# A change to a kernel

A Trainium2 kernel in raw Bass. Each change is traced through the code before it is run; then its result is given, and at the end why.

## The inputs

From the reference program:

~~~python
D_MODEL = 2048
BATCH = 1
SEQ = 256
DEPTH = 1
CHUNK = 64
EPS = 1e-6
RW_HEADS = 16
RW_HEAD_DIM = 64
RW_WIDTH = RW_HEADS * RW_HEAD_DIM
RW_DECAY_RANK = 64
RW_ICL_RANK = 64
RW_GATE_RANK = 160
RW_GN_EPS = 64e-5
RW_SPLITS = (RW_WIDTH, RW_WIDTH, RW_WIDTH, RW_DECAY_RANK, RW_ICL_RANK, RW_GATE_RANK)
RW_IN = 3 * RW_WIDTH + RW_DECAY_RANK + RW_ICL_RANK + RW_GATE_RANK
SA_HEADS = 16
SA_HEAD_DIM = 64
SA_WIDTH = SA_HEADS * SA_HEAD_DIM
SA_SCALE = SA_HEAD_DIM ** -0.5
KV_RANK = 256
IDX_HEADS = 8
IDX_DIM = 64
IDX_SCALE = (IDX_HEADS * IDX_DIM) ** -0.5
TOPK_MAX = 256
Q_BLOCK = 128
REL_BUCKETS = 32
REL_MAX_DIST = 1024
N_BRANCHES = 2
IN_SPLITS = (RW_IN, SA_WIDTH, KV_RANK, IDX_HEADS * IDX_DIM, IDX_DIM, IDX_HEADS, N_BRANCHES * D_MODEL)
IN_TOTAL = RW_IN + SA_WIDTH + KV_RANK + IDX_HEADS * IDX_DIM + IDX_DIM + IDX_HEADS + N_BRANCHES * D_MODEL
PEER_HEADS = 8
PEER_KEYS = 128
PEER_EXPERTS = PEER_KEYS * PEER_KEYS
PEER_QDIM = 256
PEER_HALF = PEER_QDIM // 2
def setup_inputs(seed=0):
    out = dict(first_inputs(seed))
    for name, value in second_inputs(seed + 1).items():
        if name != "x":
            out[name + "_2"] = value
    return out
def setup_inputs(seed=0):
    import zlib
    import numpy as np
    out = dict(_drawn_inputs(seed))
    spreads = {}
    factors = {'ln_x_w': 2.918,
     'kv_norm_g': 3.665,
     'a_out_norm_w_2': 4.53,
     'kv_norm_w_2': 4.888,
     'kv_f_bias_2': 2.699,
     'k_norm_w_2': 8.0,
     'b_norm_w_2': 4.749,
     'b_q_norm_w_2': 8.0,
     'b_out_norm_w_2': 6.084}
    for name, (base, spread) in spreads.items():
        noise = np.random.default_rng([zlib.crc32(name.encode()), seed]).standard_normal(out[name].shape)
        drawn = base * np.exp(spread * noise) if base else spread * noise
        out[name] = __import__('jax').numpy.asarray(drawn.astype(out[name].dtype))
    for name, factor in factors.items():
        out[name] = (out[name] * factor).astype(out[name].dtype)
    return out
~~~

## The kernel

This version passes the check below. Parts that the changes do not touch are left out, as marked.

~~~python
import math
import numpy as np
P = 128
T = 256
NT = T // P
D = 2048
KC = D // P
UNIT = 2048
SLOTS = 4
EPS = 1e-6
NEG = -1e30
TAKEN = -2e30
# ... lines 13 to 24 left out
C_IW = C_KV + 256
C_IK = C_IW + 8
PW = C_KV + 512
SA_SCALE = 64 ** -0.5
IDX_SCALE = (8 * 64) ** -0.5
TOPK = 64
PK = 128
PH = 8
PT = 16
HH = 16
LEV = 7
FSCALE = 128 ** -0.5
STREAM = [("w_in", 19), ("br_b", 2), ("br_a", 2), ("w_out", 4), ("wq", 4), ("u_b", 16), ("u_a", 16), ("v", 32),
          ("a_in", 16), ("a_out", 4), ("kv", 8), ("b_in", 8), ("b_out", 4)]
GROUP = {}
_g = 0
for _n, _k in STREAM:
    GROUP[_n] = _g
    _g += _k
GROUPS = _g
HK = PK // 2
LEAD = 6
def v_expert(p):
    if p < LEAD:
        return False, p
    if p >= 2 * HK - LEAD:
# ... lines 51 to 56 stand in the diff
    large = exact + (np.log(np.maximum(n, 1).astype(np.float32) / np.float32(exact))
                     / np.float32(math.log(1024 / exact)) * np.float32(nb - exact)).astype(np.int32)
    return (rel > 0) * nb + np.where(n < exact, n, np.minimum(large, nb - 1))
def constants():
    u, t = np.meshgrid(np.arange(P), np.arange(P), indexing="ij")
    same = u // CH == t // CH
    f = lambda m: m.astype(np.float32)
    c = {}
    c["ident"] = f(u == t)
    c["strict"] = f(same & (u < t))
    c["incl"] = f(same & (u <= t))
    c["suffix"] = f(same & (u > t))
    c["chunk"] = f(np.arange(P)[:, None] // CH == np.arange(NCH)[None])
    c["iota"] = f(t)
    c["token"] = np.arange(P, 2 * P, dtype=np.float32)[:, None]
    c["anti"] = f(u + t == P - 1)
    c["tri"] = f(u <= t)
    c["ones"] = np.ones((P, P), np.float32)
    p, j, tt = np.meshgrid(np.arange(P), np.arange(8), np.arange(16), indexing="ij")
    c["unit_x"] = f(tt == 8 * (p // 64) + j).reshape(P, P)
    c["offm"] = f(same & (u % CH < 16) & (t % CH >= 16))
    c["blockm"] = f(u // 16 == t // 16)
    c["i2"] = f(np.arange(P)[:, None] % HD == np.arange(HD)[None])
    tg = np.arange(P)[::-1, None, None] + P * np.arange(NT)[None, :, None]
    s = np.arange(T)[None, None]
    c["limit"] = np.where(s // 64 <= tg // 64, 3e38, NEG).astype(np.float32).reshape(P, NT * T)
# ... lines 83 to 99 left out
def build(nc, dram, consts):
# ... lines 101 to 110 left out
    def S(name):
        if name not in sems:
            sems[name] = nc.alloc_semaphore(name)
        return sems[name]
    def older():
        kept = ("landed", "hi", "lo", "unit_used", "psum_free", "prev_in", "gate_out", "mb_out", "L_in", "T_out", "T_in", "X0_in")
# ... lines 117 to 132 left out
    PS = nc.alloc_psum_tensor("PS", (P, 8, 512), F32)
    lo_w = [over(f"lo_w{i}", (P, UNIT), F32R, bump[0] + i * UNIT * 4) for i in range(SLOTS)]
    ring = [sb(f"ring{i}", (P, UNIT)) for i in range(SLOTS)]
# ... lines 136 to 160 left out
    def stream(sp, name):
        g0, n = GROUP[name], dict(STREAM)[name]
# ... lines 163 to 165 left out
        with sp.Fori(g0, g0 + n) as g:
            for s in range(SLOTS):
                sp.wait_ge(S("unit_used"), g * SLOTS + s + 1)
                sp.dma_start(ring[s][:], wst[ds(g * SLOTS + SLOTS + s, 1)].rearrange("a p f -> p (a f)"))\
                    .then_inc(S(f"landed{s}"), 16)
    chunks = [0]
    HALF = UNIT // 2
    def split_hi(a, g, s):
        a.wait_ge(S(f"landed{s}"), g * 16 + 16)
        a.copy(hi_w[s][:, 0:HALF], ring[s][:, 0:HALF]).then_inc(S(f"hi{s}"), 1)
        a.copy(hi_w[s][:, HALF:UNIT], ring[s][:, HALF:UNIT]).then_inc(S(f"hi{s}"), 1)
    def split_lo(v, g, s):
        v.wait_ge(S(f"hi{s}"), g * 2 + 1)
        v.tensor_tensor(lo_w[s][:, 0:HALF], ring[s][:, 0:HALF], hi_w[s][:, 0:HALF].bitcast(F32), ALU.subtract)
        v.wait_ge(S(f"hi{s}"), g * 2 + 2)
        v.tensor_tensor(lo_w[s][:, HALF:UNIT], ring[s][:, HALF:UNIT], hi_w[s][:, HALF:UNIT].bitcast(F32), ALU.subtract)\
            .then_inc(S(f"lo{s}"), 1)
    def dense(t, name, n, kc, a_T, at=0):
        g0 = GROUP[name] + (at if kc == 16 else at // 2)
        n0 = chunks[0]
        def one(j, c, free):
# ... lines 187 to 189 left out
            for q in range(kc // 4):
                slot = q if kc == 16 else 2 * c + q
                g = j * 2 + (g0 + c) if kc == 16 else j + g0
                t.wait_ge(S(f"lo{slot}"), g + 1)
# ... lines 194 to 204 left out
        if n // 2 > 1:
            with t.Fori(1, n // 2) as j:
# ... lines 207 to 210 left out
    def begin(eng, split, name, kc, skip=0):
        for q in range(skip, kc // 4):
            split(eng, GROUP[name], q)
    def evac(eng, split, name, n, kc, tiles, f, at=0, first=True, last=True,
             before=None, after=None, ending=None, free=True, skip=0, lead=0):
        per = kc // 4
        u0 = GROUP[name] * SLOTS + at * per
# ... lines 218 to 240 left out
        if first:
            begin(eng, split, name, kc, skip)
        pairs = n // 2
        looped = pairs - 1 if last and n % 2 == 0 else pairs
        if looped > 1:
            with eng.Fori(0, looped) as j:
                one(j, 0)
                one(j, 1)
        elif looped == 1:
# ... lines 250 to 254 left out
        if n % 2:
            one(pairs, 0, not last)
    def to(dst, off=0):
# ... lines 258 to 333 left out
    UPK, TAIL = slice(0, 65), slice(96, P)
# ... lines 335 to 388 left out
    with nc.Block() as block:
        @block.sync
        def _(sp):
# ... lines 392 to 413 left out
            def gups(hf):
# ... lines 415 to 417 left out
                sp.dma_start(up[TAIL, 0, :], dram["gate_up"][P:P + 32, hf * HC:(hf + 1) * HC]).then_inc(S("gup_in"), 16)
# ... lines 419 to 454 left out
            for c in range(4):
                cs = slice(c * 512, (c + 1) * 512)
                sp.dma_start(x[:, :, cs], x_rows[:, :, cs]).then_inc(S(f"x_in{c}"), 16)
                sp.dma_start(ring[c][:], wst[c]).then_inc(S(f"landed{c}"), 16)
# ... lines 459 to 466 left out
            for u in range(LASTU):
                sp.wait_ge(S("unit_used"), u + 1)
                sp.dma_start(ring[u % SLOTS][:], wst[u + SLOTS]).then_inc(S(f"landed{u % SLOTS}"), 16)
# ... lines 470 to 504 left out
                if u in (74, 76, 80, 82):
                    gate_b((74, 76, 80, 82).index(u))
# ... lines 507 to 509 left out
                if u in (84, 85, 87, 89):
                    mix_back((84, 85, 87, 89).index(u))
            sp.wait_ge(S("x_back"), 16)
        @block.tensor
        def _(t):
            def quarter(u, g):
# ... lines 516 to 519 left out
                elif u < OUT:
# ... lines 521 to 526 left out
                if g == 0:
                    t.wait_ge(S(f"lo{slot}"), u // SLOTS + 1)
# ... lines 529 to 582 left out
            def index(tt):
                t.wait_ge(S("iq_T"), 1)
                t.wait_ge(S("vv_sb"), 2)
                if tt:
                    t.wait_ge(S("idx_relu"), 1)
                w = P * (tt + 1)
                for h in range(8):
                    r = slice(64 * (h % 2), 64 * (h % 2) + 64)
                    at = h // 2 * w
                    bk = (3 if tt and h % 2 == 0 else 5 + (1 - tt) * (h % 2)) + at // 512
                    m = nc.tensor.matmul(PS[:, bk, at % 512:at % 512 + w], iqT[r, h // 2, tt * P:(tt + 1) * P],
                                         ikT[r, 0:w], start=True, stop=True)
                m.then_inc(S("idx_ps"), 1)
# ... lines 596 to 703 left out
            def gates_up(n):
# ... lines 705 to 710 left out
                mm_(PS[:, b, :], zT[TAIL, 0, i, :], up[TAIL, 0, :], start=False, stop=True).then_inc(S("gt_ps"), 1)
            def first(n):
# ... lines 713 to 811 left out
            for u in range(LASTU):
# ... lines 813 to 827 left out
                if b in (11, 12):
                    index(b - 11)
# ... lines 830 to 839 left out
                for g in range(4):
# ... lines 841 to 846 left out
                    if (u, g) in TURN_AT:
                        turn_y(TURN_AT.index((u, g)))
# ... lines 849 to 865 left out
                    for n in due(u, g, 10.25):
                        first(n)
# ... lines 868 to 877 left out
        def _(a):
            hi = lambda u: split_hi(a, u // SLOTS, u % SLOTS)
# ... lines 880 to 978 left out
            hi(0)
            first_chunk(1)
            hi(1)
            hi(2)
            first_chunk(2)
            hi(3)
            first_chunk(3)
            first_squares(0)
            for U in range(1, LASTU + 1):
# ... lines 988 to 995 left out
                if q == 3 and u < WIN:
# ... lines 997 to 999 left out
                    elif m == 1:
                        a.wait_ge(S("bline_out"), 16)
                        arrive(m, iqr, "iq_in")
                    elif m <= 3:
                        arrive(m, qr[m - 2], "q_in")
                    elif m <= 10:
# ... lines 1006 to 1042 left out
                if u == 33:
# ... lines 1044 to 1046 left out
                    a.copy(zT[TAIL, 0], PS[TAIL, 4, 256:512].rearrange("p (t c) -> p t c", t=NT))
# ... lines 1048 to 1050 left out
                if 4 <= u + 3 < OUT + 5:
                    hi(u + 3)
# ... lines 1053 to 1071 left out
                for g in range(4):
# ... lines 1073 to 1100 left out
                    if (U, g) in TURN_AT:
                        turned_y(TURN_AT.index((U, g)))
# ... lines 1103 to 1172 left out
        def _(v):
            lo = lambda u: split_lo(v, u // SLOTS, u % SLOTS)
# ... lines 1175 to 1235 left out
            def shift(m, k):
# ... lines 1237 to 1244 left out
                elif k == 1:
# ... lines 1246 to 1423 left out
            for c in range(4):
                if c:
                    lo(c - 1)
# ... lines 1427 to 1436 left out
            for U in range(1, LASTU + 1):
# ... lines 1438 to 1462 left out
                elif WIN + 5 <= u < OUT and (u - WIN) % 2:
# ... lines 1464 to 1475 left out
                if u + 3 < OUT + 5:
                    lo(u + 3)
# ... lines 1478 to 1544 left out
    O0, N0 = GROUP["w_out"] * SLOTS, chunks[0]
# ... lines 1546 to 1549 left out
    with nc.Block() as block:
        @block.sync
        def _(sp):
            sp.dma_start(gcol[:], dram["norm_ffn_g"]).then_inc(S("wo_gain"), 16)
            for w in range(FIRST, LAST):
                sp.wait_ge(S("unit_used"), O0 + w + 1)
                sp.dma_start(ring[w % SLOTS][:], wst[O0 + w + SLOTS]).then_inc(S(f"landed{w % SLOTS}"), 16)
# ... lines 1557 to 1559 left out
        def _(t):
            def unit(w):
# ... lines 1562 to 1566 left out
                t.wait_ge(S(f"lo{q}"), (O0 + w) // SLOTS + 1)
# ... lines 1568 to 1589 left out
        def _(a):
            hi = lambda w: split_hi(a, (O0 + w) // SLOTS, w % SLOTS)
            for w in (5, 6):
                hi(w)
            for w in range(FIRST, LAST):
# ... lines 1595 to 1599 left out
                if w + SLOTS < LAST + 2:
                    hi(w + SLOTS)
        @block.vector
        def _(v):
            lo = lambda w: split_lo(v, (O0 + w) // SLOTS, w % SLOTS)
# ... lines 1605 to 1620 left out
            for w in (5, 6):
                lo(w)
            v.wait_ge(S("wo_gain"), 16)
            for w in range(FIRST, LAST):
# ... lines 1625 to 1628 left out
                if w + SLOTS < LAST + 2:
                    lo(w + SLOTS)
# ... lines 1631 to 1642 left out
    sc = x[:].rearrange("p t (k n) -> p t k n", n=PK)
# ... lines 1644 to 1665 left out
    AHEAD = 6
    act_b = R3[:].rearrange("p k t -> p (k t)").rearrange("p (s c) -> p s c", s=AHEAD)
    tab_b = both_x[:].rearrange("p a k t -> p (a k t)").bitcast(F32).rearrange("p (t i) -> p t i", i=HK)
    act_dram = scratch("act_dram", (HK, P, T))
    act_cells = bass.AP(act_dram.tensor, 0, [[1, HK * P * T], [1, 1]])
    raw, row_at, cell_at = (over(n, (P, PK), dt, small_at + 8192 + i * PK * 4)
                            for i, (n, dt) in enumerate((("raw", F32), ("row_at", U32), ("cell_at", U32))))
    weight = route[:, 1, 2].rearrange("p h k -> p (h k)")
    one, two = (route[:, 1, k].rearrange("p h k -> p (h k)") for k in range(2))
    rows = {"x0": x[:, 0, :], "h1": lanes(hot1), "h2": lanes(hot2), "g0": GG[:, 0:8, :].rearrange("p i t -> p (i t)")}
    x1 = x[:, 1, :]
    assert XQ == after_r3 + 2 * NT * D * 4
    xq = hot2.rearrange("p a q c -> p (a q c)")
    qjunk = over("qjunk", (P, D), F32, small_at)
    Q0, QN, QF = GROUP["wq"] * SLOTS, 16, 3
    qx_at = lambda i: (i // 4, slice(4 * (i % 4), 4 * (i % 4) + 4))
    XF = (5, 6, 7, 8, 9, 10, 11, 12)
    KEYS_T, KEYS_S = (8, 10, 12), (9, 11, 13)
    fgain = hot1.rearrange("p a q c -> p (a q c)")
    junk = hot2.rearrange("p a q c -> p (a q c)")
    W0, A0 = GROUP["u_b"] * SLOTS, GROUP["a_in"] * SLOTS
    EARLY = 3
    tile = lambda tt: slice(tt * P, (tt + 1) * P)
    NB, NB0 = T // 8, P // 8
    ROUTED, STEADY = 37, 36
    AT = [40 * KC + 364 * j // NB for j in range(NB)]
    AT_UNIT = [at // KC for at in AT]
    at_unit = lambda i: [j for j in range(NB) if AT_UNIT[j] == i]
# ... lines 1694 to 1700 stand in the diff
    adds_v = lambda p: list(range(ADDS_U + ADDS_V * min(p, SPAN_V) // SPAN_V, ADDS_U + ADDS_V * min(p + 1, SPAN_V) // SPAN_V))
    add_tick = {s: i for i in range(HK) for s in adds_u(i)} | {s: HK + p for p in range(VB) for s in adds_v(p)}
    G0_FROM, X0_UNTIL = ADDS_U + 12, PK - 16
    row_of, row_turn, row_before, last = {}, {}, {}, {"x0": -1, "h1": -1, "h2": -1}
    turns = {n: 0 for n in rows}
    for s in range(PK):
        if s == G0_FROM:
            last["g0"] = -1
        if s == X0_UNTIL:
            x0_done = last.pop("x0")
        n = min(last, key=lambda k: (last[k], k != "x0", k))
        turns[n] += 1
        row_of[s], row_turn[s], row_before[s], last[n] = n, turns[n], last[n], s
    fetch_tick = {s: add_tick[row_before[s]] + 1 if row_before[s] >= 0 else (ADD0 if s < 3 else add_tick[s] - 6) for s in range(PK)}
    fetches = lambda tick: [s for s in range(3, PK) if fetch_tick[s] == tick]
    assert all(fetch_tick[s] < add_tick[s] for s in range(3, PK)) and sorted(add_tick) == list(range(PK))
    X0_BACK = add_tick[x0_done] - HK + 3
    CELLS = 32
    with nc.Block() as block:
        @block.sync
        def _(sp):
            def refill(g0, n):
                with sp.Fori(g0, g0 + n) as g:
                    for s in range(SLOTS):
                        sp.wait_ge(S("unit_used"), g * SLOTS + s + 1)
                        sp.dma_start(ring[s][:], wst[ds(g * SLOTS + SLOTS + s, 1)].rearrange("a p f -> p (a f)"))\
                            .then_inc(S(f"landed{s}"), 16)
# ... lines 1728 to 1731 left out
            for w in range(QF, QN):
                sp.wait_ge(S("unit_used"), Q0 + w + 1)
                sp.dma_start(ring[w % SLOTS][:], wst[Q0 + w + SLOTS]).then_inc(S(f"landed{w % SLOTS}"), 16)
            def refill_unit(w):
                g, s = divmod(w, SLOTS)
                sp.wait_ge(S("unit_used"), W0 + w + 1)
                sp.dma_start(ring[s][:], wst[W0 + SLOTS + w]).then_inc(S(f"landed{s}"), 16)
# ... lines 1739 to 1742 left out
            def load_act(k):
                s = k % AHEAD
                sp.dma_start(act_b[:, s, :], act_dram[k][:, 0:P]).then_inc(S(f"act_in{s}"), 16)
            with sp.Fori(0, STEADY // SLOTS) as j:
                for s in range(SLOTS):
                    sp.wait_ge(S("unit_used"), j * SLOTS + (W0 + s + 1))
                    sp.dma_start(ring[s][:], wst[ds(j * SLOTS + (W0 + SLOTS + s), 1)].rearrange("a p f -> p (a f)"))\
                        .then_inc(S(f"landed{s}"), 16)
# ... lines 1751 to 1763 left out
            refill(GROUP["u_a"], 1)
# ... lines 1765 to 1767 left out
            for k in range(AHEAD):
                load_act(k)
            refill(GROUP["u_a"] + 1, HK // SLOTS - 1)
# ... lines 1771 to 1773 left out
            for p in range(VB):
                refill_unit(VB + p)
                sparse, k = v_expert(p)
                if sparse and k + AHEAD < HK:
                    load_act(k + AHEAD)
# ... lines 1779 to 1781 left out
                if p == LAST_A - 4:
                    for dst, name in ((gcol[:], "a_norm_w"), (gcol2[:], "norm_final_w")):
                        sp.dma_start(dst, dram[name]).then_inc(S("xa_col"), 16)
                if p == LAST_A + 1:
                    sp.wait_ge(S("added"), PK)
                    sp.dma_start(fgain[:], bcast("norm_final_g")).then_inc(S("fgain"), 16)
            for u in range(EARLY):
                sp.wait_ge(S("unit_used"), A0 + u + 1)
                sp.dma_start(ring[u][:], wst[A0 + SLOTS + u]).then_inc(S(f"landed{u}"), 16)
        @block.tensor
        def _(t):
            def u_unit(g, s, ua, between=()):
                t.wait_ge(S("gelu_free"), g * 4 + (ua * HK + s + 1))
                t.wait_ge(S(f"lo{s}"), g + (GROUP[("u_b", "u_a")[ua]] + 1))
# ... lines 1796 to 1803 left out
            def burst(j):
                t.wait_ge(S("hot"), j + 1)
                t.wait_ge(S("gated"), j + 1)
                if j >= 2:
                    t.wait_ge(S("G_copy"), j - 1)
                    t.wait_ge(S("staged"), min(j - 1, NB0))
                for q in range(8):
                    m = nc.tensor.matmul(PS[:, 4 + 2 * (j % 2) + q // 4, q % 4 * PK:(q % 4 + 1) * PK], hot1[:, j % 2, q, :], hot2[:, j % 2, q, :],
                                         start=True, stop=True)
                m.then_inc(S("G"), 1)
            def v_products(g, s, tt, c, first=False, last=False):
                for p, (ga, wa) in enumerate(((hi_g, hi_w), (hi_g, lo_w), (lo_g, hi_w))):
                    m = nc.tensor.matmul(PS[:, 4 * tt + c, :], ga[:, s, tt * P:(tt + 1) * P],
                                         wa[s][:, c * 512:(c + 1) * 512], start=first and p == 0, stop=last and p == 2)
                return m
            def v_dense(g, s, first=False, last=False):
                t.wait_ge(S(f"lo{s}"), g + (GROUP["v"] + 1))
                t.wait_ge(S("g_lo"), g * 4 + (s + 1))
                for tt in (1, 0):
                    if first:
                        if tt:
                            t.wait_ge(S("G_copy"), NB)
                            t.wait_ge(S("staged"), NB0)
                        else:
                            t.wait_ge(S("gelu_free"), 2 * HK + 4)
                    for c in range(4):
                        m = v_products(g, s, tt, c, first, last and tt == 1)
# ... lines 1831 to 1836 stand in the diff
                for c in range(4):
                    m = v_products(g, s, 0, c, False, last)
                    if last and c < 3:
                        m.then_inc(S("v_bank"), 1)
                m.then_inc(S("unit_used"), 1)
            def q_unit(w):
                m, q = divmod(w, SLOTS)
                if q == 0 and m >= 2:
                    for tt in range(NT):
                        t.wait_ge(S(f"psum_free{tt}"), chunks[0] + m - 1)
                t.wait_ge(S(f"lo{q}"), (Q0 + w) // SLOTS + 1)
                for tt in range(NT):
                    for k in range(4):
                        kk = q * 4 + k
                        for p, (xa, wa) in enumerate(((hi_q, hi_w), (hi_q, lo_w), (lo_q, hi_w))):
                            mm = nc.tensor.matmul(PS[:, 2 * (m % 2) + tt, :], xa[:, kk, tt * P:(tt + 1) * P], wa[q][:, k * 512:(k + 1) * 512],
                                                  start=(kk == 0 and p == 0), stop=(kk == KC - 1 and p == 2))
                mm.then_inc(S("unit_used"), 1)
            def turn_normed(i):
                tt, r = qx_at(i)
                t.wait_ge(S("xf_normed"), tt + 1)
                if i >= 2:
                    t.wait_ge(S("xf_lo"), i - 1)
                for k in range(4):
                    at = (r.start + k) * P
                    m = nc.tensor.transpose(PS[:, 4 + i % 2, k * P:(k + 1) * P], xq[:, at:at + P], ident[:])
# ... lines 1863 to 1880 left out
            for w in range(QF, QN):
                q_unit(w)
                if w in XF:
                    turn_normed(XF.index(w))
                if w in KEYS_T:
                    turn_queries(KEYS_T.index(w))
                if w in KEYS_S:
                    key_scores(KEYS_S.index(w))
            t.wait_ge(S("xf_lo"), 8)
            for s in range(SLOTS):
                if s % 2 == 0:
                    for tt in range(NT):
                        t.wait_ge(S(f"psum_free{tt}"), chunks[0] + 3 + s // 2)
                u_unit(0, s, 0)
                if s == 0:
                    turn_queries(3)
                if s == 1:
                    key_scores(3)
            with t.Fori(1, STEADY // SLOTS) as g:
                for s in range(SLOTS):
                    u_unit(g, s, 0)
            for i in range(STEADY, HK):
                u_unit(i // 4, i % 4, 0, at_unit(i))
                if i == ROUTED:
                    for tt in range(NT):
                        t.wait_ge(S("route"), tt + 1)
                        for k in range(3):
                            m = nc.tensor.transpose(PS[:, 4 + tt, k * P:(k + 1) * P], route[:, tt, k].rearrange("p h k -> p (h k)"), ident[:])
                        m.then_inc(S("route_ps"), 1)
# ... lines 1910 to 1922 stand in the diff
                    if c >= 2:
                        t.wait_ge(S("xa_lo"), 2 * (c - 2) + tt + 1)
                    for k in range(4 * c, 4 * c + 4):
                        m = nc.tensor.transpose(PS[:, 4 + 2 * (c % 2) + tt, (k % 4) * P:(k % 4 + 1) * P], x[:, tt, k * P:(k + 1) * P], ident[:])
                    m.then_inc(S("xa_turn"), 1)
            def a_unit(u):
                t.wait_ge(S(f"lo{u}"), A0 // SLOTS + 1)
                t.wait_ge(S("xa_lo"), 2 * u + 2)
                for tt in range(NT):
                    for k in range(4):
                        kk = u * 4 + k
                        for p, (xa, wa) in enumerate(((hi_x, hi_w), (hi_x, lo_w), (lo_x, hi_w))):
                            m = nc.tensor.matmul(PS[:, tt, :], xa[:, kk, tile(tt)], wa[u][:, k * 512:(k + 1) * 512],
                                                 start=(kk == 0 and p == 0), stop=False)
                m.then_inc(S("unit_used"), 1)
            turn_next(0)
            turn_next(1)
            a_unit(0)
            turn_next(2)
            turn_next(3)
            a_unit(1)
            a_unit(2)
# ... lines 1945 to 1954 stand in the diff
                if sparse:
                    a.wait_ge(S("gb_mul"), k + 1)
                    a.copy(hi_g[:, p % SLOTS, 0:P], act_b[:, k % AHEAD, :]).then_inc(S("g_hi"), 1)
                else:
                    a.wait_ge(S("gg_mul"), k + 1)
                    a.copy(hi_g[:, p % SLOTS, :], GG[:, k, :]).then_inc(S("g_hi"), 1)
            def gate(j):
                a.wait_ge(S("hot"), j + 1)
                for q in range(8):
                    m = a.mul(hot2[:, j % 2, q, :], hot2[:, j % 2, q, :], R3[:, 2, 8 * j + q:8 * j + q + 1])
                a.drain().then_inc(S("gated"), 1)
            def stage(j):
                if j >= 2:
                    a.wait_ge(S(f"other_out{j % 2}"), 16 * (j // 2))
                a.wait_ge(S("G_copy"), j + 1)
                b = 4 + 2 * (j % 2)
                a.copy(staged[:, j % 2], PS[:, b:b + 2, :].rearrange("p b (n i) -> p (b n) i", i=PK)[:, :, 0:HK])
                a.drain().then_inc(S("staged"), 1)
            def queries(c):
                for tt in range(NT):
                    a.wait_ge(S("pq_ps"), 2 * c + tt + 1)
                    a.copy(qT_[:, 4 * c:4 * c + 4, tt * P:(tt + 1) * P], PS[:, 6 + tt, :].rearrange("p (k c) -> p k c", k=4))\
                        .then_inc(S("pq_sb"), 1)
            def scores_in(c):
                if c == 0:
# ... lines 1980 to 1984 left out
            a.nop().then_inc(S("gelu_free"), 4)
# ... lines 1986 to 1991 left out
            for w in range(QF, QN):
# ... lines 1993 to 1997 left out
                if w in XF:
                    i = XF.index(w)
# ... lines 2000 to 2002 left out
                if w in KEYS_T:
                    queries(KEYS_T.index(w))
                if w in KEYS_S:
                    scores_in(KEYS_S.index(w))
                if 7 <= w + SLOTS < QN:
                    split_hi(a, (Q0 + w + SLOTS) // SLOTS, w % SLOTS)
                elif QN <= w + SLOTS < QN + 3:
                    hi(w + SLOTS - QN)
            queries(3)
            hi(3)
            scores_in(3)
            for w in range(2 * HK):
# ... lines 2015 to 2024 left out
                elif w >= HK + SLOTS:
                    a.wait_ge(S("gg_mul"), w - HK - SLOTS + 1)
                a.wait_ge(S("unit_used"), W0 + w + 1)
                a.activation(act_stage(w), PS[:, w % SLOTS, 0:T], ACT.Gelu).then_inc(S("gelu_free"), 1)
                if w:
                    hi(w + SLOTS - 1)
# ... lines 2031 to 2040 left out
            for p in range(VB):
                if p + 2 < VB:
                    high(p + 2)
                hi(VB + p + SLOTS - 1)
# ... lines 2045 to 2060 left out
            hi(4 * HK + 3)
            for tt in range(NT):
                a.wait_ge(S("x_normed"), tt + 1)
                squares(tt, 1)
        @block.gpsimd
        def _(g):
            def fetch(s):
                n = row_of[s]
                if row_before[s] >= 0:
                    g.wait_ge(S("added"), row_before[s] + 1)
                elif n == "g0":
                    g.wait_ge(S("unit_used"), W0 + VB + LEAD + 2 * (7 - LEAD) + 2)
                elif n in ("h1", "h2"):
                    g.wait_ge(S("G"), NB)
                g.indirect_dma_start(rows[n], None, dram["v_rows"], bass.IndirectOffsetOnAxis(ap=row_at[:, s:s + 1], axis=0),
                                     bounds_check=HK * P - 1, oob_is_err=False).then_inc(S(f"row_{n}"), 16)
            def cell(s):
                g.indirect_dma_start(raw[:, s:s + 1], None, act_cells, bass.IndirectOffsetOnAxis(ap=cell_at[:, s:s + 1], axis=0),
                                     bounds_check=HK * P * T - 1, oob_is_err=False).then_inc(S(f"cells{s // CELLS}"), 16)
            def lo(w):
                split_lo(g, (W0 + w) // SLOTS, w % SLOTS)
            for w in range(HK):
                lo(w)
                if w == 48:
                    g.wait_ge(S("row_at"), 1)
                    fetch(0)
            for s in (1, 2):
# ... lines 2088 to 2112 stand in the diff
                all_ = iota[:].unsqueeze(1).broadcast_to((P, 8, PK))
                if j >= 2:
                    v.wait_ge(S("G"), j - 1)
                v.tensor_tensor(hot2[:, j % 2], all_, wide(1), ALU.is_equal)
                v.tensor_tensor(hot1[:, j % 2], all_, wide(0), ALU.is_equal)
                v.drain().then_inc(S("hot"), 1)
            def copied(j):
                if j == 0:
                    for s in range(SLOTS):
                        v.wait_ge(S(f"act_out{s}"), 16 * (AT_UNIT[0] // SLOTS))
                v.wait_ge(S("G"), j + 1)
                b = 4 + 2 * (j % 2)
                got = PS[:, b:b + 2, :].rearrange("p b (n i) -> p (b n) i", i=PK)
                v.tensor_copy(GG[:].rearrange("p i t -> p t i")[:, 8 * j:8 * j + 8, :], got[:, :, HK:PK])
                v.drain().then_inc(S("G_copy"), 1)
            def places():
                v.tensor_scalar(two, two, float(PK), None, ALU.mult)
                v.drain()
                v.tensor_tensor(one, one, two, ALU.add)
                v.drain()
                v.tensor_scalar(cell_at[:], one, float(T), token[:], ALU.mult, ALU.add)
                v.memset(raw[:], 0.0)
                v.drain()
                v.tensor_copy(row_at[:], one)
                v.drain().then_inc(S("row_at"), 1)
            def weigh(n):
                cs = slice(n * CELLS, n * CELLS + CELLS)
                v.wait_ge(S(f"cells{n}"), 16 * CELLS)
                v.tensor_tensor(weight[:, cs], weight[:, cs], raw[:, cs], ALU.mult)
                v.drain()
            def add_row(s):
                n = row_of[s]
                if s == 0:
                    v.wait_ge(S("x_again"), 16)
                v.wait_ge(S(f"row_{n}"), 16 * row_turn[s])
                v.scalar_tensor_tensor(out=x1, in0=rows[n], scalar=weight[:, s:s + 1], in1=x1, op0=ALU.mult, op1=ALU.add)
                v.drain().then_inc(S("added"), 1)
            def times_a(i):
                v.wait_ge(S("gelu_free"), HK + i + 5)
                v.tensor_tensor(GG[:, i, :], GG[:, i, :], act_stage(HK + i), ALU.mult).then_inc(S("gg_mul"), 1)
            def times_b(k):
                if k == 0:
                    v.wait_ge(S("tab_in"), 16)
                v.wait_ge(S(f"act_in{k % AHEAD}"), 16 * (k // AHEAD) + 16)
                o = act_b[:, k % AHEAD, :]
                v.tensor_tensor(o, o, tab_b[:, :, k], ALU.mult).then_inc(S("gb_mul"), 1)
# ... lines 2159 to 2164 stand in the diff
                split_lo(v, (Q0 + w) // SLOTS, w % SLOTS)
            v.wait_ge(S("xf_sq"), 1)
            v.reciprocal(rstat[:, 4:6], rstat[:, 2:4])
            v.drain().then_inc(S("xf_rstd"), 1)
            for w in range(QF, QN):
                m, q = divmod(w, SLOTS)
                if q == 3:
                    v.wait_ge(S("unit_used"), Q0 + w + 1)
                    v.tensor_scalar(Q[:, 0, m * 512:(m + 1) * 512], PS[:, 2 * (m % 2), :], rstat[:, 4:5], None, ALU.mult)\
                        .then_inc(S("psum_free0"), 1)
                if w in (XF[0] - 2, XF[4] - 1):
                    tt = (XF[0] - 2, XF[4] - 1).index(w)
                    if tt:
                        v.wait_ge(S("xf_turn"), 4)
                    v.tensor_scalar(xq, x[:, tt, :], rstat[:, 4 + tt:5 + tt], None, ALU.mult)
                    v.drain().then_inc(S("xf_normed"), 1)
                if w in XF:
                    i = XF.index(w)
                    tt, r = qx_at(i)
                    cs = slice(tt * P, (tt + 1) * P)
                    v.wait_ge(S("xf_turn"), i + 1)
                    v.tensor_tensor(xT[:, r, cs], PS[:, 4 + i % 2, :].rearrange("p (k c) -> p k c", k=4),
                                    gcol[:, r].unsqueeze(2).broadcast_to((P, 4, P)), ALU.mult).then_inc(S("xf_T"), 1)
                    v.wait_ge(S("xf_hi"), i + 1)
                    v.tensor_tensor(lo_x[:, r, cs], xT[:, r, cs], hi_x[:, r, cs].bitcast(F32), ALU.subtract).then_inc(S("xf_lo"), 1)
# ... lines 2190 to 2225 left out
                    v.tensor_tensor(oneh, ppf[:, c].unsqueeze(3).broadcast_to((P, PH, PT, PT)),
                                    iota[:, 0:PT].unsqueeze(1).unsqueeze(1).broadcast_to((P, PH, PT, PT)), ALU.is_equal)
                    v.drain()
                    v.tensor_tensor(oneh, oneh, i2[:, :, c, :].unsqueeze(2).broadcast_to((P, PH, PT, PT)), ALU.mult)
                    v.drain()
                    v.tensor_reduce(route[:, tt, c], oneh, X, ALU.add)
                v.wait_ge(S("top_exp"), tt + 1)
                v.tensor_reduce(zsum[:, 0, :], route[:, tt, 2], X, ALU.add)
                v.drain()
                v.reciprocal(zsum[:, 1, :], zsum[:, 0, :])
                v.drain()
                v.tensor_tensor(route[:, tt, 2], route[:, tt, 2], zsum[:, 1, :].unsqueeze(2).broadcast_to((P, PH, PT)), ALU.mult)
                v.drain().then_inc(S("route"), 1)
            v.wait_ge(S("R3"), 1)
            build(0)
            build(1)
            places()
            for i in range(ROUTED, HK):
                for j in at_unit(i):
                    copied(j)
                    if j + 2 < NB:
                        build(j + 2)
            lo(HK)
            lo(HK + 1)
            for i in range(HK):
# ... lines 2251 to 2258 stand in the diff
                    v.drain()
                    v.wait_ge(S("other_out0"), 8 * NB0)
                    v.wait_ge(S("other_out1"), 8 * NB0)
                    low(0)
# ... lines 2263 to 2268 stand in the diff
                    v.drain()
                if p + 2 < VB:
# ... lines 2271 to 2276 stand in the diff
                    for c in range(4):
                        v.wait_ge(S("v_bank"), c + 1)
                        o = x1[:, c * 512:(c + 1) * 512]
                        v.tensor_tensor(o, o, PS[:, 4 + c, :], ALU.add).then_inc(S("x_added"), 1)
            v.wait_ge(S("x_again"), 32)
            for c in range(4):
                if c < 3:
                    v.wait_ge(S("v_bank"), 4 + c + 1)
                else:
                    v.wait_ge(S("unit_used"), W0 + 2 * VB)
                o = x[:, 0, c * 512:(c + 1) * 512]
                v.tensor_tensor(o, o, PS[:, c, :], ALU.add).then_inc(S("x_added"), 1)
            v.drain()
            def turned_next(c):
                r = slice(4 * c, 4 * c + 4)
                for tt in range(NT):
                    v.wait_ge(S("xa_turn"), 2 * c + tt + 1)
                    v.tensor_tensor(xT[:, r, tile(tt)], PS[:, 4 + 2 * (c % 2) + tt, :].rearrange("p (k c) -> p k c", k=4),
                                    gcol[:, r].unsqueeze(2).broadcast_to((P, 4, P)), ALU.mult).then_inc(S("xa_T"), 1)
                for tt in range(NT):
                    v.wait_ge(S("xa_hi"), 2 * c + tt + 1)
                    v.tensor_tensor(lo_x[:, r, tile(tt)], xT[:, r, tile(tt)], hi_x[:, r, tile(tt)].bitcast(F32), ALU.subtract)\
                        .then_inc(S("xa_lo"), 1)
            def rstd(tt, k):
                v.wait_ge(S("xa_sq"), 2 * k + tt + 1)
# ... lines 2302 to 2308 left out
            lo(4 * HK + 2)
# ... lines 2310 to 2317 left out
            lo(4 * HK + 3)
# ... lines 2319 to 2373 left out
    U0, N0 = GROUP["a_in"] * SLOTS, chunks[0]
# ... lines 2375 to 2391 left out
    with nc.Block() as block:
        @block.sync
        def _(sp):
# ... lines 2395 to 2397 left out
            for u in range(EARLY, LASTU):
                sp.wait_ge(S("unit_used"), U0 + u + 1)
                sp.dma_start(ring[u % SLOTS][:], wst[U0 + u + SLOTS]).then_inc(S(f"landed{u % SLOTS}"), 16)
# ... lines 2401 to 2407 left out
        def _(t):
            def unit(u):
                m, q = divmod(u, SLOTS)
                t.wait_ge(S(f"lo{q}"), (U0 + u) // SLOTS + 1)
# ... lines 2412 to 2415 left out
                for tt in range(NT):
                    if u == KU:
                        t.wait_ge(S("psum_free1"), N0 + KU // SLOTS - 1)
                    elif q == 0 and 2 * m + tt >= 3:
# ... lines 2420 to 2459 left out
            def weights(n):
# ... lines 2461 to 2465 left out
                at = lambda l, c: PS[c, 5 + l // 4, (l % 4) * P + c.start:(l % 4) * P + c.stop]
                for l in range(top):
                    half = 1 << l
                    late = lambda ap: ap.rearrange("p (b z) -> p b z", z=2 * half)[:, :, half:2 * half]
                    for c in HALVES:
                        nc.tensor.matmul(late(at(l, c)), Ek[:, l, c], late(Eq[:, l, c]), start=True, stop=True)
                nc.tensor.matmul(PS[0:64, 5 + top // 4, (top % 4) * P + 64:(top % 4 + 1) * P], Ek[:, top, 0:64], Eq[:, top, 64:P], start=True, stop=True)
                for c in HALVES:
                    m = nc.tensor.matmul(at(LEV, c), qkT[:, n % 2, 1, c], qkT[:, n % 2, 0, c], start=True, stop=True)
# ... lines 2475 to 2527 left out
        def _(a):
            hi = lambda u: split_hi(a, (U0 + u) // SLOTS, u % SLOTS)
# ... lines 2530 to 2533 left out
            def arrive(m):
# ... lines 2535 to 2541 left out
                elif kind == 1:
# ... lines 2543 to 2547 left out
            def forget(c, k):
# ... lines 2549 to 2557 left out
                elif k == 3:
# ... lines 2559 to 2561 left out
                elif k == 5:
# ... lines 2563 to 2601 left out
            hi(4)
            hi(5)
# ... lines 2604 to 2608 left out
            for u in range(EARLY, LASTU):
# ... lines 2610 to 2627 left out
                if u == EARLY:
                    hi(6)
# ... lines 2630 to 2632 left out
                if u + SLOTS < SPLIT:
                    hi(u + SLOTS)
# ... lines 2635 to 2665 left out
        def _(v):
            both = lambda ap: ap.unsqueeze(1).broadcast_to((P, NT, 512))
            lo = lambda u: split_lo(v, (U0 + u) // SLOTS, u % SLOTS)
            def forget(c, k):
# ... lines 2670 to 2675 left out
                elif k == 2:
# ... lines 2677 to 2682 left out
                elif k == 4:
# ... lines 2684 to 2687 left out
                elif k == 5:
                    v.drain()
                    v.tensor_tensor(kk[:], lu[:], lt[:], ALU.subtract)
                elif k == 6:
# ... lines 2692 to 2714 left out
            def weigh(c):
                v.wait_ge(S(f"row_in{c % 2}"), 16 * (c // 2) + 48)
                for tt in range(NT):
                    for h in range(4 * c, 4 * c + 4):
                        hs_ = slice(h * P, (h + 1) * P)
                        n = tt * HH + h
                        v.scalar_tensor_tensor(out=hq[:, tt, hs_], in0=hq[:, tt, hs_], scalar=hst[:, 2, n:n + 1],
                                               in1=row[c % 2][:, (h - 4 * c) * P:(h - 4 * c + 1) * P], op0=ALU.mult, op1=ALU.mult)
                v.drain().then_inc(S("h_weighed"), 1)
# ... lines 2724 to 2759 left out
            lo(4)
            lo(5)
# ... lines 2762 to 2774 left out
            for u in range(EARLY, LASTU):
# ... lines 2776 to 2789 left out
                if u == 50:
                    rstd(0, 3, 1)
                    weigh(0)
                if u in (52, 56):
                    weigh({52: 1, 56: 2}[u])
                if u == 61:
                    rstd(3, 1, 2)
                    weigh(3)
                if u == EARLY:
                    lo(6)
# ... lines 2800 to 2802 left out
                if u == 51:
                    lo(u - 1 + SLOTS)
                if u + SLOTS < SPLIT and u != 50:
                    lo(u + SLOTS)
# ... lines 2807 to 2838 left out
    KU0, U0, N0 = GROUP["kv"] * SLOTS, GROUP["b_in"] * SLOTS, chunks[0] + 8
# ... lines 2840 to 2852 left out
    with nc.Block() as block:
        @block.sync
        def _(sp):
# ... lines 2856 to 2858 left out
            for w in range(KB, KL):
                sp.wait_ge(S("unit_used"), KU0 + w + 1)
                sp.dma_start(ring[w % SLOTS][:], wst[KU0 + w + SLOTS]).then_inc(S(f"landed{w % SLOTS}"), 16)
# ... lines 2862 to 2873 left out
        def _(t):
            def unit(u):
# ... lines 2876 to 2879 left out
                t.wait_ge(S(f"lo{q}"), (U0 + u) // SLOTS + 1)
# ... lines 2881 to 2937 left out
            def unit_kv(w):
# ... lines 2939 to 2942 left out
                t.wait_ge(S(f"lo{q}"), (KU0 + w) // SLOTS + 1)
# ... lines 2944 to 3005 left out
        def _(a):
            hi = lambda u: split_hi(a, (U0 + u) // SLOTS, u % SLOTS)
# ... lines 3008 to 3090 left out
            for u in range(LASTU):
# ... lines 3092 to 3114 left out
                if u + SLOTS < LASTU:
                    hi(u + SLOTS)
# ... lines 3117 to 3125 left out
        def _(v):
            lo = lambda u: split_lo(v, (U0 + u) // SLOTS, u % SLOTS)
# ... lines 3128 to 3260 left out
            for u in range(LASTU):
# ... lines 3262 to 3280 left out
                if u in FINISH:
                    c = FINISH.index(u)
# ... lines 3283 to 3297 left out
                if u + SLOTS < LASTU:
                    lo(u + SLOTS)
# ... lines 3300 to 3304 left out
def layout(inputs):
# ... lines 3306 to 3310 left out
    u = a["peer_u"][0].reshape(PK, PK, KC, P).transpose(1, 3, 2, 0).reshape(PK, P, UNIT)
    vv = a["peer_v"][0].reshape(PK, PK, D).transpose(1, 0, 2)
    kv = a["kv_w_2"]
    parts = [*(dense_units(m) for m in w_in), dense_units(a["w_branch_dsa"][0]), dense_units(a["w_branch_rwkv"][0]),
             dense_units(a["w_out"][0]), dense_units(a["w_peer_query"][0]), u, *(vv[i if sparse else HK + i][None] for sparse, i in map(v_expert, range(PK)))]
# ... lines 3316 to 3357 left out
~~~

## The check

Each version is built for the chip and then run in the instruction-level simulator with its race detector on. The run must end, and the outputs must be finite and agree with the reference within bounds. A version can fail by a data race, a semaphore race, a deadlock, NaN or inf, wrong values, a read of memory that it has not written, or a refusal by the build. The simulator fills memory that was never written with NaN and refuses most reads of bytes that still belong to an earlier tile. The race detector takes semaphore waits and drains, with what follows from them, as order. Queue order serves between TensorE's matmuls and transposes, except in the row-tile case below; on another engine it does not order a compute instruction's write after an earlier compute instruction's read, whatever the distance. It also counts as data races, when nothing orders them, two engines on one PSUM bank and 32-partition quadrant, reads included; two matmuls from different row tiles of one tiling mode into one bank and quadrant; and two Pool instructions in which different Q7 cores both read or both write the same 16 partitions, the cores being counted from each operand's start partition. A wait on an engine's compute instruction covers its earlier compute instructions. Most reads of SBUF or PSUM bytes last written under another tensor's name are refused, padding included.

## Change 1, to the kernel above

~~~diff
--- before.py
+++ after.py
@@ -51,6 +51,8 @@
         return True, p - HK
     k = (p - LEAD) // 2
     return ((p - LEAD) % 2 == 0, k) if (p - LEAD) % 2 == 0 else (False, LEAD + k)
+def v_whole(p):
+    return v_expert(p)[0] and p % 4 == 0
 def rel_bucket(rel):
     nb, exact = 16, 8
     n = np.abs(rel)
@@ -1694,7 +1696,7 @@
     UA, VB = HK, 2 * HK
     LAST_A, LAST_V = VB - LEAD - 1, VB - 1
     act_stage = lambda w: (act_early if w < AT_UNIT[0] else act_late)[:, w % SLOTS, :]
-    ADD0, ADDS_U = 10, HK - 10
+    ADD0, ADDS_U = 14, HK - 14
     ADDS_V = PK - ADDS_U
     SPAN_V = LAST_A - 2
     adds_u = lambda i: [i - ADD0] if i >= ADD0 else []
@@ -1831,6 +1833,15 @@
                         if last and tt == 1:
                             m.then_inc(S("v_bank"), 1)
                 m.then_inc(S("unit_used"), 1)
+            def v_whole_half(g, s, k, last=False):
+                t.wait_ge(S(f"landed{s}"), g * 16 + (GROUP["v"] * 16 + 16))
+                t.wait_ge(S("g_lo"), g * 4 + (s + 1))
+                for c in range(4):
+                    m = nc.tensor.matmul(PS[:, c, :], act_b[:, k % AHEAD, :], ring[s][:, c * 512:(c + 1) * 512],
+                                         start=False, stop=last)
+                    if last and c < 3:
+                        m.then_inc(S("v_bank"), 1)
+                m.then_inc(S("unit_used"), 1)
             def v_half(g, s, last=False):
                 t.wait_ge(S(f"lo{s}"), g + (GROUP["v"] + 1))
                 t.wait_ge(S("g_lo"), g * 4 + (s + 1))
@@ -1910,13 +1921,20 @@
             with t.Fori(0, HK // SLOTS) as g:
                 for s in range(SLOTS):
                     u_unit(g, s, 1)
+            def v_unit(g, p, **mark):
+                sparse, k = v_expert(p)
+                if v_whole(p):
+                    v_whole_half(g, p % SLOTS, k, **mark)
+                else:
+                    (v_half if sparse else v_dense)(g, p % SLOTS, **mark)
+            ROUND, TAIL = 3 * SLOTS, 3 * SLOTS
             for p in range(2 * SLOTS):
-                (v_half if v_expert(p)[0] else v_dense)(p // SLOTS, p % SLOTS, **({"first": True} if p == 0 else {}))
-            with t.Fori(2, (VB - 2 * SLOTS) // SLOTS) as g:
-                for s in range(SLOTS):
-                    (v_half if v_expert(2 * SLOTS + s)[0] else v_dense)(g, s)
-            for p in range(VB - 2 * SLOTS, VB):
-                (v_half if v_expert(p)[0] else v_dense)(p // SLOTS, p % SLOTS, **({"last": True} if p in (LAST_A, LAST_V) else {}))
+                v_unit(p // SLOTS, p, **({"first": True} if p == 0 else {}))
+            with t.Fori(0, (VB - TAIL - 2 * SLOTS) // ROUND) as n:
+                for i in range(ROUND):
+                    v_unit(n * 3 + (2 + i // SLOTS), 2 * SLOTS + i)
+            for p in range(VB - TAIL, VB):
+                v_unit(p // SLOTS, p, **({"last": True} if p in (LAST_A, LAST_V) else {}))
             def turn_next(c):
                 t.wait_ge(S("x_added"), 4 + c + 1)
                 for tt in range(NT):
@@ -1945,10 +1963,17 @@
         @block.scalar
         def _(a):
             def hi(w):
-                if w < 4 * HK + SLOTS:
+                if VB <= w < 2 * VB and v_whole(w - VB):
+                    a.wait_ge(S(f"landed{w % SLOTS}"), (W0 + w) // SLOTS * 16 + 16)
+                    a.drain().then_inc(S(f"hi{w % SLOTS}"), 2)
+                elif w < 2 * VB + SLOTS:
                     split_hi(a, (W0 + w) // SLOTS, w % SLOTS)
             def high(p):
                 sparse, k = v_expert(p)
+                if v_whole(p):
+                    a.wait_ge(S("unit_used"), W0 + VB + p - 3)
+                    a.drain().then_inc(S("g_hi"), 1)
+                    return
                 if p < SLOTS:
                     a.wait_ge(S("gg_mul"), HK - SLOTS + p + 1)
                 a.wait_ge(S("unit_used"), W0 + VB + p - 3)
@@ -2088,25 +2113,24 @@
                 fetch(s)
             for s in range(SLOTS):
                 g.wait_ge(S(f"act_out{s}"), 16 * (HK // SLOTS))
-            for s in range(2 * CELLS):
+            for s in range(CELLS):
                 cell(s)
-            for i in range(ADD0, HK):
+            for i in range(ADD0 - 2, HK):
                 for s in fetches(i):
                     fetch(s)
-                at = 2 * CELLS + 4 * (i - ADD0)
-                for s in range(at, min(at + 4, PK)):
+                at = CELLS + 2 * (i - ADD0 + 2)
+                for s in range(at, min(at + 2, PK)):
                     cell(s)
-            lo(VB)
-            lo(VB + 2)
             for p in range(VB):
                 for s in fetches(HK + p):
                     fetch(s)
-                if p % 2 and p + SLOTS - 1 < VB:
-                    lo(VB + p + SLOTS - 1)
         @block.vector
         def _(v):
             def lo(w):
-                if HK <= w < VB or VB <= w < 2 * VB and w % 2 or 2 * VB <= w < 2 * VB + SLOTS:
+                if VB <= w < 2 * VB and v_whole(w - VB):
+                    v.wait_ge(S(f"hi{w % SLOTS}"), (W0 + w) // SLOTS * 2 + 2)
+                    v.drain().then_inc(S(f"lo{w % SLOTS}"), 1)
+                elif HK <= w < 2 * VB + SLOTS:
                     split_lo(v, (W0 + w) // SLOTS, w % SLOTS)
             def build(j):
                 wide = lambda k: R3[:, k, 8 * j:8 * j + 8].unsqueeze(2).broadcast_to((P, 8, PK))
@@ -2159,6 +2183,9 @@
             def low(p):
                 sparse, k = v_expert(p)
                 v.wait_ge(S("g_hi"), p + 1)
+                if v_whole(p):
+                    v.drain().then_inc(S("g_lo"), 1)
+                    return
                 src, w = (act_b[:, k % AHEAD, :], P) if sparse else (GG[:, k, :], T)
                 v.tensor_tensor(lo_g[:, p % SLOTS, 0:w], src, hi_g[:, p % SLOTS, 0:w].bitcast(F32), ALU.subtract).then_inc(S("g_lo"), 1)
             for w in (5, 6):
@@ -2251,8 +2278,8 @@
                 lo(HK + i + SLOTS - 2)
                 if i:
                     times_a(i - 1)
-                if i in (9, 12, 36, 38):
-                    weigh((9, 12, 36, 38).index(i))
+                if i in (ADD0 - 1, 36, 52):
+                    weigh((ADD0 - 1, 36, 52).index(i))
                 for s in adds_u(i):
                     add_row(s)
                 if i == HK - 1:
@@ -2263,6 +2290,7 @@
                     low(1)
             times_a(HK - 1)
             v.drain()
+            lo(VB + 2)
             for p in range(VB):
                 if p + 3 < VB and v_expert(p + 3)[0]:
                     times_b(v_expert(p + 3)[1])
@@ -2271,6 +2299,8 @@
                     low(p + 2)
                 if p < VB - 1:
                     lo(VB + p + SLOTS - 1)
+                if p == 5:
+                    weigh(3)
                 for s in adds_v(p):
                     add_row(s)
                 if p == LAST_A + 1:
~~~

### Trace

1. Hunks in order.
- `v_whole(p)`: sparse v units with p % 4 == 0.
- `ADD0, ADDS_U` become 14 and 50. This moves the `add_tick`, `fetch_tick`, `G0_FROM` and `X0_BACK` values, and so the `row_*` buffers.
- `v_whole_half`: one fp32 product of `act_b` and `ring[s]` into banks 0-3. It waits `landed{s}` and `g_lo` and increments `unit_used`.
- PE v loop: 8 units, then a `Fori` of 12-unit rounds, then a tail of 12.
- Scalar `hi`/`high`: whole units drain and increment `hi{s}` by 2 and `g_hi` by 1.
- Pool: cells regrouped, all v-phase `lo` calls removed.
- Vector `lo`/`low`: takes every v unit, with drains for whole ones. `lo(VB + 2)` is added. `weigh` moves to i = 13, 36, 52 and p = 5.

2. Which p are whole? `v_expert`: p < 6 is dense, even p from 6 to 121 is sparse with k = (p-6)//2, and p >= 122 is sparse with k = p-64. So whole = 8, 12, ..., 120, 124. All use slot 0, with k = 1, 3, ..., 57, 60.

3. Does the PE loop cover all units with the right slot, g and k? VB = 128, so (128-12-8)/12 = 9 rounds. Trip n, index i gives p = 8+12n+i and g = 3n+2+i//4 = p//4. The slot is (8+i) % 4 = p % 4. Sparsity has period 2 and wholeness has period 4. `k % AHEAD` has period 6 in k, which is 12 in p. First trip i=0: p=8, k=1, act slot 1. Middle trip n=4: p=56, k=25, 25 % 6 = 1. Last trip n=8: p=104..115, where p=104 has k=49 and slot 1. No p >= 122 falls in the loop. The tail is 116..127 with real p. `first` reaches p=0, which is dense. `last` reaches 121 (dense) and 127 (half), and all three functions accept it. The local `TAIL` hides the slice only within this tensor function, whose printed lines use no slice of that name. Lines 1863-1880 are left out.

4. Is the new matmul legal, and are its operands the right bytes? `act_b` is a view of `R3`, 768 columns as 6 x 128. `scalar.copy(hi_g..., act_b...)` and the subtract treat it as fp32, and `ring` is the tensor that `split_lo` subtracts from as plain fp32. The output is 512 fp32, one bank each, banks 0-3. `v_half` also uses banks 0-3, `start=False`, after p=0 set them up with `first`. The written values are hi+lo in full, so the sum agrees. Rows are the same 128 tokens (tt = 0).

5. Is `ring[0]` landed and kept? The PE waits g*16 + GROUP["v"]*16 + 16, and the landing of unit VB+p is number GROUP["v"]+p//4+1 for that slot, so the values match. The refill of the slot waits `unit_used >= W0 + w + 1`, raised by the last of the four matmuls. TensorE matmuls complete in program order, by the Trainium skill's TensorE page. `ring` is safe.

6. Is `act_b` ready for the PE, which does not wait `gb_mul`? `times_b(k)` for p runs in vector iteration p-3. `low(p)` runs in iteration p-2, as wait `g_hi`, then `v.drain().then_inc(S("g_lo"), 1)`. The PE waits g_lo >= g*4+s+1 = p+1. The drain orders the multiply first. The reload `load_act(k + AHEAD)` follows `refill_unit(VB + p)`, which waited for unit p, so the reload comes after the PE read. For p=124, k=60 is never reloaded, since k+6 exceeds 63.

7. Can scalar or vector fall behind, because the PE skips `lo{s}` on whole units? Scalar issues `hi(VB+p)` in iteration p-3 and `high(p)` in p-2. Vector issues `lo(VB+p)` in p-3 and `low(p)` in p-2. `g_lo` p+1 therefore implies both bookkeeping steps ran. Counts: `hi0` goes up 2 per unit as before, `lo0` 1, `g_hi` and `g_lo` 1. A later `split_lo` waiting g*2+1 still finds its own increment.

8. Are `hi_w`, `lo_w`, `hi_g` and `lo_g` overwritten early? Slot 0 is whole for every p >= 8, so it is next written by the a_in units. Their `hi` waits a landing that follows unit 124. Other slots keep the chain unit_used, landed, hi, lo. `high(p)` waits `unit_used >= W0+VB+p-3`, so unit p-4 is done.

9. Is every v unit split exactly once after Pool lost its share? Vector calls `lo(HK+i+2)` for i=0..63, reaching VB+1. Then comes `lo(VB + 2)`. Then `lo(VB+p+3)` for p=0..126 covers VB+3 to 257. Units 258 and 259 follow later. `lo(VB)` was a no-op on vector before and is now live. No gap and no double. The Pool's own `lo` stops at HK-1.

10. Could the newly live calls deadlock? `lo(VB)` at i=62 needs scalar `hi(128)`, issued at w=125. That needs gg_mul >= 58, and times_a(57) ran at i=58. The landing needs unit 124, and unit 125's `lo` was vector i=59. `lo(VB+2)` needs `hi(130)` at w=127, gg_mul >= 60, already past. In the v loop, `lo(VB+p+3)` needs unit p-1 done, whose `low` was iteration p-3 and `lo` p-4. `high(2)` needs gg_mul 63, which times_a(62) at i=63 gives. `high(3)` needs 64, times_a(63) before the loop. The placement of high(0) and high(1) is in left-out lines, but their conditions did not change. Nothing closes a cycle.

11. Add schedule. adds_u: i=14..63 gives s=0..49. adds_v: 50 + 78*min(p,119)//119, reaching 128 at p=118. The sorted assertion holds. Row 3 has fetch tick 15 and add tick 17. With three rows at less than one add per tick, fetch precedes add. s=62 is the first g0: add tick p=19, fetch tick p=13. The Pool waits W0+VB+10, so unit 9 (GG index 7) is finished. Vector reaches iteration 7 (`low(9)`) without this row.

12. Cells and weights. The Pool issues 0..31, then 32+2(i-12) from i=12: cells 62,63 at i=27, 94,95 at i=43, 126,127 at i=59. weigh(1) at i=36 needs fetches with ticks up to 27, whose adds are at i <= 26. weigh(2) at i=52 needs adds at i <= 42, weigh(3) at p=5 those up to i=58. All precede. Uses: s=32 at i=46, s=64 at p=22, s=96 near p=71, each after its `weigh`. weigh(0) at i=13 precedes s=0 at i=14. The wait is the full 16*32, so no partial DMA count passes.

13. Does the x[:,0] return still fit? X0_UNTIL is 112, so the last x0 row is added near p=90, and X0_BACK is about three later, inside the 128 units. The lines that issue the reload are left out. PE unit X0_BACK requires vector iteration X0_BACK-2, after that add. `fgain` waits `added` >= PK, reached at p=118, before 122.

14. Weighing. No fault was found on any schedule. The riskiest access is the PE's direct read of `act_b` without `gb_mul`. It is closed by `v.drain().then_inc(S("g_lo"), 1)` before it and by the `unit_used` wait in `refill_unit` after it. Residual doubt rests on left-out sync and scalar lines and on the affine register expression `(n*3+2)*16`. The forecast is a pass.

Verdict before the run: it passes the check (chance of passing: 86 in 100).

### Result

The version passed the check. It also gave the right result on a Trainium2 chip.

## Why change 1 passed

A near version failed with a semaphore race:

~~~text
SemaphoreRace: Activation (I-13718) increments semaphore 157:g_hi from 8 to 9 and is not ordered after DVE (I-16951)'s wait for it >= 6, which can be met by Activation (I-13702) (incremented it to 6) and also by this update: on hardware the wait may pass after either.
~~~

From that version to this one:

~~~diff
--- before.py
+++ after.py
@@ -1966,5 +1966,5 @@
                 if VB <= w < 2 * VB and v_whole(w - VB):
                     a.wait_ge(S(f"landed{w % SLOTS}"), (W0 + w) // SLOTS * 16 + 16)
-                    a.nop().then_inc(S(f"hi{w % SLOTS}"), 2)
+                    a.drain().then_inc(S(f"hi{w % SLOTS}"), 2)
                 elif w < 2 * VB + SLOTS:
                     split_hi(a, (W0 + w) // SLOTS, w % SLOTS)
@@ -1973,5 +1973,5 @@
                 if v_whole(p):
                     a.wait_ge(S("unit_used"), W0 + VB + p - 3)
-                    a.nop().then_inc(S("g_hi"), 1)
+                    a.drain().then_inc(S("g_hi"), 1)
                     return
                 if p < SLOTS:
@@ -2130,5 +2130,5 @@
                 if VB <= w < 2 * VB and v_whole(w - VB):
                     v.wait_ge(S(f"hi{w % SLOTS}"), (W0 + w) // SLOTS * 2 + 2)
-                    v.nop().then_inc(S(f"lo{w % SLOTS}"), 1)
+                    v.drain().then_inc(S(f"lo{w % SLOTS}"), 1)
                 elif HK <= w < 2 * VB + SLOTS:
                     split_lo(v, (W0 + w) // SLOTS, w % SLOTS)
@@ -2185,5 +2185,5 @@
                 v.wait_ge(S("g_hi"), p + 1)
                 if v_whole(p):
-                    v.nop().then_inc(S("g_lo"), 1)
+                    v.drain().then_inc(S("g_lo"), 1)
                     return
                 src, w = (act_b[:, k % AHEAD, :], P) if sparse else (GG[:, k, :], T)
~~~

The easiest place to break is the bare signal in `high(p)`. `a.drain().then_inc(S("g_hi"), 1)` does no copy, yet shares a counter with the copies of other units.

The message's values identify the pair. The increment from 8 to 9 is `high(8)`, the first whole unit. The wait for >= 6 is `low(5)`, properly met by the copy of `high(5)`.

`high(8)` first waits `unit_used` >= W0 + VB + 5, so v unit 4 is done. That covers `low(4)` and its wait for 5, but not `low(5)`. In the near version `a.nop()` signalled there. A nop runs on the sequencer and does not wait for earlier engine instructions to complete, so its increment may land before those of the copies for units 5 to 7. The count could then reach 6 with `high(5)` unfinished.

The drain waits until the engine is idle. Increments 6, 7 and 8 have then landed, and the ninth cannot be what meets the wait for 6. The rule is the Trainium skill's PSUM page, on nop and drain; the message agrees with it.

The trace in hindsight. One premise is false, though nothing rests on it: step 11 has three rows "at less than one add per tick", but from i = 14 to 63 there is exactly one add per tick, and each fetch tick still comes two before its add. Step 6 comes nearest to the deciding point: it closes the PE's unguarded `act_b` read with `v.drain().then_inc(S("g_lo"), 1)`. Step 7 gives the issue order and counts increments ("`g_hi` and `g_lo` 1") but never asks whether the increment for unit 8 could land ahead of those for units 5 to 7, which is the risk that the near version shows. So the trace closed the data risk, but not the semaphore-order risk on `g_hi`.

Recounted and correct: nine rounds, slot 1 for `act_b`, `lo` up to 257, row 62 at p=19, cells 126 and 127 at i=59, and the last x0 add at p=90.

Steps 3, 10, 13 and 14 leave points to left-out lines. The pass settles for this program the doubts over the register expression, the placement of `high(0)` and `high(1)`, and the x0 reload.

To carry over. When a change replaces a compute instruction by a bare signal on a counter that earlier instructions of the same engine also raise, list the waits for lower values still open at that point, and check that the signal is ordered after each such wait or after the increments that the wait counts, as a drain orders it and a bare nop does not.
